# A change to a kernel

A Trainium2 kernel in Tile. Each change is traced through the code before it is run; then its result is given, and at the end why.

## The inputs

From the reference program:

~~~python
D_MODEL = 1024
BATCH = 1
SEQ = 512
DEPTH = 1
CHUNK = 64
ATT_HEADS = 8
HEAD_DIM = 64
ATT_WIDTH = ATT_HEADS * HEAD_DIM
LRU_WIDTH = D_MODEL - ATT_WIDTH
LRU_BLOCKS = 8
LRU_BLOCK_DIM = LRU_WIDTH // LRU_BLOCKS
CONV_WIDTH = 4
LRU_C = 8.0
Q_BLOCK = 128
N_GROUPS = 4
EXPERTS_PER_GROUP = 8
TOP_K_INNER = 2
D_EXPERT = 256
RMS_EPS = 1e-6
IN_SIZES = (ATT_WIDTH, ATT_WIDTH, ATT_WIDTH, ATT_HEADS, LRU_WIDTH, LRU_WIDTH)
IN_COLS = sum(IN_SIZES)
kernel_name = 'hymba_fox_rglru_hmoe_block'
_drawn_inputs = setup_inputs
def setup_inputs(seed: int = 0) -> dict:
    key = jax.random.key(seed)
    ks = jax.random.split(key, 24)
    nrm = jax.random.normal
    L, D, G, E, F = DEPTH, D_MODEL, N_GROUPS, EXPERTS_PER_GROUP, D_EXPERT
    a0 = jax.random.uniform(ks[10], (L, LRU_WIDTH), minval=0.9, maxval=0.999)
    sig = a0 ** (1.0 / LRU_C)
    lam = jnp.log(sig) - jnp.log1p(-sig)
    return {
        'x': nrm(ks[0], (BATCH, SEQ, D), jnp.float32),
        'mix_norm': 1.0 + 0.05 * nrm(ks[1], (L, D), jnp.float32),
        'w_in': nrm(ks[2], (L, D, IN_COLS), jnp.float32) * D ** -0.5,
        'b_forget': jnp.linspace(1.0, 6.0, ATT_HEADS, dtype=jnp.float32) + 0.1 * nrm(ks[3], (L, ATT_HEADS), jnp.float32),
        'conv_w': nrm(ks[4], (L, CONV_WIDTH, LRU_WIDTH), jnp.float32) * CONV_WIDTH ** -0.5,
        'conv_b': 0.02 * nrm(ks[5], (L, LRU_WIDTH), jnp.float32),
        'w_a': nrm(ks[6], (L, LRU_BLOCKS, LRU_BLOCK_DIM, LRU_BLOCK_DIM), jnp.float32) * LRU_BLOCK_DIM ** -0.5,
        'b_a': 0.02 * nrm(ks[7], (L, LRU_BLOCKS, LRU_BLOCK_DIM), jnp.float32),
        'w_x': nrm(ks[8], (L, LRU_BLOCKS, LRU_BLOCK_DIM, LRU_BLOCK_DIM), jnp.float32) * LRU_BLOCK_DIM ** -0.5,
        'b_x': 0.02 * nrm(ks[9], (L, LRU_BLOCKS, LRU_BLOCK_DIM), jnp.float32),
        'lru_lambda': lam,
        'w_out': nrm(ks[11], (L, D, D), jnp.float32) * D ** -0.5,
        'ffn_norm': 1.0 + 0.05 * nrm(ks[12], (L, D), jnp.float32),
        'w_group': nrm(ks[13], (L, D, G), jnp.float32) * D ** -0.5,
        'b_group': 0.01 * nrm(ks[14], (L, G), jnp.float32),
        'w_inner': nrm(ks[15], (L, G, D, E), jnp.float32) * D ** -0.5,
        'b_inner': 0.01 * nrm(ks[16], (L, G, E), jnp.float32),
        'w_gate': nrm(ks[17], (L, G, E, D, F), jnp.float32) * D ** -0.5,
        'w_up': nrm(ks[18], (L, G, E, D, F), jnp.float32) * D ** -0.5,
        'w_down': nrm(ks[19], (L, G, E, F, D), jnp.float32) * F ** -0.5,
        'final_norm': 1.0 + 0.05 * nrm(ks[20], (D,), jnp.float32),
    }
def setup_inputs(seed=0):
    import zlib
    import numpy as np
    out = dict(_drawn_inputs(seed))
    spreads = {}
    factors = {'b_a': 29.923, 'b_x': 6.488, 'b_group': 3.851, 'b_inner': 3.699}
    for name, (base, spread) in spreads.items():
        noise = np.random.default_rng([zlib.crc32(name.encode()), seed]).standard_normal(out[name].shape)
        drawn = base * np.exp(spread * noise) if base else spread * noise
        out[name] = __import__('jax').numpy.asarray(drawn.astype(out[name].dtype))
    for name, factor in factors.items():
        out[name] = (out[name] * factor).astype(out[name].dtype)
    return out
~~~

## The kernel

This version passes the check below. Parts that the changes do not touch are left out, as marked.

~~~python
from contextlib import ExitStack
import concourse.bass as bass
import concourse.tile as tile
from concourse import mybir
from concourse._compat import with_exitstack
from concourse.masks import make_identity
F32 = mybir.dt.float32
F32R = mybir.dt.float32r
BF16 = mybir.dt.bfloat16
F16 = mybir.dt.float16
I32 = mybir.dt.int32
AF = mybir.ActivationFunctionType
ALU = mybir.AluOpType
AX = mybir.AxisListType
PSUM = bass.MemoryType.PSUM
P = 128
D = 1024
T = 512
NT = T // P
KT = D // P
NH = 8
DH = 64
NG = 4
EG = 8
NE = NG * EG
NS = NE - EG
F = 256
CAP = 32
EPS = 1e-6
H2S = 2.0 ** 16
CS = 2.0 ** 15
C1 = 2.0 ** 11
NRING = 12
SLOT = 2080
NRING_M = 4
NRING_B = 2
# ... lines 37 to 43 stand in the diff
                 w_out, ffn_norm, w_group, b_group, w_inner, b_inner, w_gate, w_up, w_down, final_norm, out):
    nc = tc.nc
    def pool(name, bufs=1, **kw):
        return tc.alloc_tile_pool(name=name, bufs=bufs, reuse_waits="tile", **kw)
    pinned = [0]
    def pin(ins, level=1):
        if pinned[0] >= level:
            tc.keep_in_program_order(ins)
        return ins
    def mm(out_, lhsT, rhs, start, stop):
        pin(nc.tensor.matmul(out=out_, lhsT=lhsT, rhs=rhs, start=start, stop=stop))
    def mm3(out_, lhs, rhs, start, stop):
        (ah, al), (bh, bl) = lhs, rhs
        mm(out_, ah, bh, start, False)
        mm(out_, ah, bl, False, False)
        mm(out_, al, bh, False, stop)
    def tr(out_, in_, n=P):
        pin(nc.tensor.transpose(out=out_, in_=in_, identity=ident[0:n, 0:n]))
    def tt(out_, a, b, op):
        return pin(nc.vector.tensor_tensor(out=out_, in0=a, in1=b, op=op), 2)
    def ts(out_, a, s1, op0, s2=None, op1=ALU.bypass):
        pin(nc.vector.tensor_scalar(out=out_, in0=a, scalar1=s1, scalar2=s2, op0=op0, op1=op1), 2)
    def stt(out_, a, s, b, op0, op1):
        pin(nc.vector.scalar_tensor_tensor(out=out_, in0=a, scalar=s, in1=b, op0=op0, op1=op1), 2)
    def tt_copy(out_, a):
        pin(nc.vector.tensor_copy(out=out_, in_=a), 2)
    def act(out_, in_, func, **kw):
        pin(nc.scalar.activation(out=out_, in_=in_, func=func, **kw), 2)
    def split(hi, lo, src, eng=None):
        act(hi, src, AF.Copy)
        if eng is None:
            return tt(lo, src, hi.bitcast(F32), ALU.subtract)
        return eng.tensor_tensor(out=lo, in0=src, in1=hi.bitcast(F32), op=ALU.subtract)
    def load(out_, in_):
        return tc.keep_in_program_order(nc.sync.dma_start(out=out_, in_=in_))
    def newton(y, t, v):
        tt(t, y, y, ALU.mult)
        stt(t, t, -0.5, v, ALU.mult, ALU.mult)
        stt(y, t, 1.5, y, ALU.add, ALU.mult)
    def rsqrt(ssq, seed_act):
        shape = list(ssq.shape)
        v, y, t = (work.tile(shape, F32, name=f"rs_{i}", tag=f"rs_{i}{shape[1]}", bufs=2) for i in range(3))
        ts(v, ssq, 1.0 / D, ALU.mult, EPS, ALU.add)
        if seed_act:
            act(y, ssq, AF.Sqrt, scale=1.0 / D, bias=eps[:, 0:1])
            nc.vector.reciprocal(out=y, in_=y)
            newton(y, t, v)
        else:
            ts(y.bitcast(I32), v.bitcast(I32), -0.5, ALU.mult, float(0x5F3759DF), ALU.add)
            for _ in range(3):
                newton(y, t, v)
        return y
    def log1p_half(e, tag):
        shape = list(e.shape)
        s, s2, a = (work.tile(shape, F32, name=f"lp_{i}", tag=f"{tag}{i}") for i in range(3))
        ts(s, e, 2.0, ALU.add)
        nc.vector.reciprocal(out=s, in_=s)
# ... lines 101 to 107 left out
    def bc(ap, shape, axis):
        return ap.unsqueeze(axis).broadcast_to(list(shape))
    keep = pool("keep")
    small = pool("small", bufs=2)
    hold = pool("hold", bufs=3)
    work = pool("work")
    ring = pool("ring", bufs=NRING, side="right")
    attn = pool("attn", side="right")
    ps = pool("ps", space=PSUM)
    def psum(tag):
        return ps.tile([P, 512], F32, name="ps_" + tag, tag=tag, bufs={"mm": 2, "tr": 2, "lg": 3, "pv": 1}[tag])
    def slot(dt=F32):
        return ring.tile([P, SLOT], dt, name="slot", tag="slot")
# ... lines 121 to 124 left out
    def w4(name, shape=None, dt=F32):
        return work.tile(shape or [P, D], dt, name=name, tag="w4", bufs=2)
    def w2(name, shape=None, dt=F32):
        return work.tile(shape or [P, T], dt, name=name, tag="w2", bufs=6)
    def hold8():
        return hold.tile([P, 2048], F32R, name="hold8", tag="hold8")
    xs = keep.tile([P, NT, D], F32, name="xs")
# ... lines 132 to 159 left out
    ident = keep.tile([P, P], F32, name="ident")
# ... lines 161 to 167 left out
    def norm_x(t):
# ... lines 169 to 171 left out
        inv = rsqrt(ssq, True)
# ... lines 173 to 176 left out
    def transpose_h(t, h):
        for kk in range(2):
            pt = psum("tr")
# ... lines 180 to 216 left out
    for r0, n, src in ((0, 16, conv_w[0].rearrange("w (c p) -> (w c) p", p=P)),
                       (16, 4, conv_b[0].rearrange("(c p) -> c p", p=P)),
                       (20, 4, b_a[0].rearrange("(c b) j -> c (b j)", b=2)),
                       (24, 4, b_x[0].rearrange("(c b) j -> c (b j)", b=2)),
                       (28, 4, lru_lambda[0].rearrange("(c p) -> c p", p=P))):
# ... lines 222 to 256 left out
    iota1 = keep.tile([P, CAP], F16, name="iota1")
    nc.gpsimd.tensor_copy(out=iota1, in_=iota_f)
    before = work.tile([P, EG, EG], BF16, name="before")
# ... lines 260 to 289 left out
    def run(gen):
        for _ in gen:
            pass
# ... lines 293 to 318 left out
        act(ti_, ti_, AF.Sqrt, scale=0.25)
# ... lines 320 to 331 left out
        act(g2, g2, AF.Tanh, scale=0.7978845608028654)
# ... lines 333 to 348 left out
    pt = psum("tr")
# ... lines 350 to 355 left out
    act(el, el, AF.Exp, scale=-1.0)
# ... lines 357 to 374 left out
    lf = work.tile([P, NT, NH], F32, name="lf", bufs=1)
# ... lines 376 to 379 left out
        act(ef, ef, AF.Exp, scale=-1.0)
# ... lines 381 to 383 left out
    def cumulate():
        pc = psum("lg")
# ... lines 386 to 391 left out
    def cumulate_q():
        pt = psum("tr")
# ... lines 394 to 418 left out
        for kk in range(2):
# ... lines 420 to 474 left out
        nc.vector.reduce_max(out=nb, in_=pl[:, 0:n], axis=AX.X, negate=True)
# ... lines 476 to 479 left out
    def normalize(qb, pe, sm):
        n = (qb + 1) * P
        nc.vector.reciprocal(out=sm, in_=sm)
        ts(pe[:, 0:n], pe[:, 0:n], sm[:, 0:1], ALU.mult)
    def transpose_p(qb, pe):
        n = (qb + 1) * P
        pt = psum("tr")
        for kt in range(qb + 1):
            tr(pt[:, kt * P:(kt + 1) * P], pe[:, kt * P:(kt + 1) * P])
        pT = w2("pT")
        act(pT[:, 0:n], pt[:, 0:n], AF.Copy)
        return pT
    pvs, oTs = {}, {}
    def weigh(qb, hp, pTs):
        if hp == 0:
            pvs[qb] = psum("pv")
        pv = pvs[qb]
        for kt in range(qb + 1):
            for hh in range(2):
                hd = hp * 2 + hh
                mm(pv[hh * DH:(hh + 1) * DH, hp * P:(hp + 1) * P], vv[:, kt, hd * DH:(hd + 1) * DH],
                   pTs[hh][:, kt * P:(kt + 1) * P], kt == 0, kt == qb)
        if hp == 3:
            oT = work.tile([P, 2, 4, P], F32R, name="oT", bufs=1)
            oTs[qb] = [oT[:, i] for i in range(2)]
            split(oTs[qb][0], oTs[qb][1], pv.rearrange("p (c t) -> p c t", t=P))
    def fill_att(qb):
        for n in range(2):
            yield from out_unit(lambda k: [o[:, k, :] for o in oTs[qb]], wa[n], qb, n)
    lg = work.tile([P, NT, NG + NE], F32, name="lg")
    pos1 = keep.tile([P, NT, NG, EG], F16, name="pos1")
    c16 = keep.tile([P, NT, NG, 3, EG], F16, name="c16")
    over = small.tile([P, 2], F32, name="over", bufs=1)
    cnt = [small.tile([P, NS], F32, name=f"cnt{i}", bufs=1) for i in range(2)]
    h2h, h2l, moe = [], [], []
    def fill_router(t):
        ssq = work.tile([P, 1], F32, name="ssq", bufs=2)
        x_kp = xs[:, t, :].rearrange("t (p k) -> t k p", k=KT)
        h2T = w4("h2T", [P, KT, P])
        act(h2T.rearrange("p k t -> p (k t)"), xs[:, t, :], AF.Square, accum_out=ssq)
        for kk in range(2):
            pt = psum("tr")
            for k in range(4):
                tr(pt[:, k * P:(k + 1) * P], x_kp[:, kk * 4 + k, :])
            if kk:
                act(h2T[:, 4:8, :], pt.rearrange("p (k t) -> p k t", t=P), AF.Copy)
            else:
                nc.vector.tensor_copy(out=h2T[:, 0:4, :], in_=pt.rearrange("p (k t) -> p k t", t=P))
        yield
        inv = rsqrt(ssq, False)
        yield
        pr = psum("tr")
        for k in range(KT):
# ... lines 533 to 539 stand in the diff
            h2h.extend([a[:, 0:D], a[:, D:]])
        if t == 0:
            c = hold.tile([P, 4 * D], F16, name="h2l", tag="hold8")
            h2l.extend([c[:, i * D:(i + 1) * D] for i in range(4)])
# ... lines 544 to 561 stand in the diff
        tt(c[:, :, :, 0], c[:, :, :, 0], bc(before[:, 0:n, 0:n], sh, 1), ALU.mult)
        pin(nc.vector.reduce_sum(out=r, in_=c.rearrange("p t e i f -> p t e (i f)"), axis=AX.X), 2)
    def route(hf):
# ... lines 565 to 586 stand in the diff
        mm(pr[:, 0:NE], stri, mf[:, 0, :], True, True)
        mm(pr[:, NE:2 * NE], onesb, mf[:, 0, :], True, False)
        mm(pr[:, NE:2 * NE], stri, mf[:, 1, :], False, True)
        pn = pr[:, 2 * NE:2 * NE + NS]
        mm(pn, onesb, mf[:, 0, EG:], True, False)
        mm(pn, onesb, mf[:, 1, EG:], False, True)
        if hf:
            tt(cnt[1], pn, cnt[0], ALU.add)
        else:
            tt_copy(cnt[0], pn)
        stt(pos1[:, tl], pr[:, 0:2 * NE].rearrange("p (t g e) -> p t g e", t=2, g=NG), 1.0, msk, ALU.add, ALU.mult)
# ... lines 598 to 621 stand in the diff
        stt(o1, o1, C1, cp[:, :, 1], ALU.mult, ALU.subtract)
        ts(cp[:, :, 2], o1, C1, ALU.mult)
        sh = [P, 2, NG, 3 * EG]
        tt(c16[:, tl].rearrange("p t g i e -> p t g (i e)"), bc(go, sh, 3),
           bc(cp.rearrange("p t i e -> p t (i e)"), sh, 2), ALU.mult)
        yield
    flex, urgent = [fill_gate(), fill_lru()], []
    def fill(units, n):
        while n and units:
            try:
                next(units[0])
                n -= 1
            except StopIteration:
                units.pop(0)
    def after(qb):
        yield from fill_att(qb)
        while lru_parts[0] < 8 + 2 * (qb + 1):
            fill(flex, 1)
        yield from fill_router(qb)
        if qb % 2:
            yield from route(qb // 2)
    items = [(qb, hd) for qb in range(NT) for hd in range(NH)]
    st = {}
    pairs = [(qb, hp) for qb in range(NT) for hp in range(4)]
    stage_q(*pairs[0])
    for i in range(len(items) + 3):
        if i >= PIN_FROM:
            pinned[0] = 1
# ... lines 650 to 655 left out
        if 0 <= i - 2 < len(items):
            st[i - 2].append(transpose_p(items[i - 2][0], st[i - 2][0]))
        if 0 <= i - 3 < len(items):
# ... lines 659 to 661 left out
            if hd == NH - 1 and qb < NT - 1:
                urgent.append(after(qb))
# ... lines 664 to 668 left out
    moe.append(pool("moe", bufs=2, side="right"))
    ident16 = moe[0].tile([P, P], F16, name="ident16", bufs=1)
    nc.gpsimd.tensor_copy(out=ident16, in_=ident)
    slotid = []
    bdm = moe[0].tile([P, 3, 4], F32, name="bdm", bufs=1)
# ... lines 674 to 680 left out
    slotid.append(moe[0].tile([P, NS // 4], F32, name="slotid", bufs=1))
# ... lines 682 to 685 left out
    ring_b = []
    def pst(tag):
        return psum({"gu": "mm", "gz": "lg", "y": "tr", "tr": "pv"}[tag])
    n_chunk = [0]
    first_load = []
    def chunk():
        i = n_chunk[0] % (NRING + NRING_M + NRING_B)
        n_chunk[0] += 1
        if i >= NRING + NRING_M:
            return ring_b[0].tile([P, 2048], F32, name="slot_b", tag="slot_b", bufs=NRING_B)
        if 8 <= i < 8 + NRING_M:
            return moe[0].tile([P, 2048], F32, name="slot_m", tag="slot_m", bufs=NRING_M)
# ... lines 698 to 700 left out
    def first_rank(g):
        return 0 if g == LIGHT else g * EG
# ... lines 703 to 705 left out
    def experts(g, q):
        if g == 0:
            return [slice(q * 4 + e, q * 4 + e + 1) for e in range(4)]
        r0 = first_rank(g) + q * 4
        lds, vals = nc.values_load_multi_w_load_instructions(
            ids[0][0:1, r0:r0 + 4], engines=[mybir.EngineType.SP], min_val=EG, max_val=NE - 1,
            skip_runtime_bounds_check_because="the ranks of the experts are a permutation, whatever the tokens")
        for ld in lds:
            tc.keep_in_program_order(ld)
        return [bass.ds(v, 1) for v in vals]
    def load_gate_up(ex, kc=2):
        gu = [[None] * 4 for _ in range(KT)]
        ec = 4 // kc
        for k in range(0, KT, kc):
            for e in range(0, 4, ec):
                w = chunk().rearrange("p (e u k f) -> p e u k f", e=ec, u=2, k=kc)
                for e2 in range(ec):
                    for u, src in ((0, wg_v), (1, wu_v)):
                        ld = load(w[:, e2, u], src[ex[e + e2]].rearrange("o p k f -> (o p) k f")[:, k:k + kc])
                        if not first_load:
                            first_load.append(ld)
                            tc.add_manual_dep(ld.ins, last_split[-1].ins.name,
                                              mybir.DependencyInfo(mybir.DependencyClass.NoSync,
                                                                   mybir.DependencyReason.SCHED_ONLY),
                                              reason="the slots go to the output weights first")
                for k2 in range(kc):
                    for e2 in range(ec):
                        gu[k + k2][e + e2] = w[:, e2, :, k2]
        return gu
    def load_down(ex, halves=False):
        dn = [[[], []] for _ in range(2)]
        if halves:
            for n in range(2):
                for j in range(2):
                    w = chunk().rearrange("p (e d) -> p e d", e=4)
                    for e in range(4):
                        load(w[:, e], wd_v[ex[e]].rearrange("o r d -> (o r) d")[j * P:(j + 1) * P, n * 512:(n + 1) * 512])
                        dn[n][j].append(w[:, e])
            return dn
        for j in range(2):
            for e in range(0, 4, 2):
                w = chunk().rearrange("p (e d) -> p e d", e=2)
                for e2 in range(2):
                    load(w[:, e2], wd_v[ex[e + e2]].rearrange("o r d -> (o r) d")[j * P:(j + 1) * P])
                    for n in range(2):
                        dn[n][j].append(w[:, e2, n * 512:(n + 1) * 512])
        return dn
    posp, rank1 = [], []
    def sort_parts():
        def y_tile(i, shape, dt):
            return ring_b[0].tile(shape, dt, name=f"srt{i}", tag=f"y{i}", bufs=2)
        io = iota1[:, 0:NS]
        sq2 = [P, NS, NS]
        key = y_tile(0, [P, NS], F32)
        cmp_ = y_tile(1, sq2, F16)
        stt(key, cnt[1], float(CAP), io, ALU.mult, ALU.add)
        tt(cmp_, bc(key, sq2, 1), bc(key, sq2, 2), ALU.is_le)
        rank1.append(moe[0].tile([P, NS], F32, name="rank1", bufs=1))
        pin(nc.vector.reduce_sum(out=rank1[0], in_=cmp_, axis=AX.X), 2)
        yield
        oh = y_tile(1, sq2, F16)
        tt(oh, bc(rank1[0], sq2, 1), bc(io, sq2, 2), ALU.is_equal)
        ex = y_tile(0, sq2, F16)
        tt(ex[0:1], oh[0:1], bc(io[0:1], [1, NS, NS], 1), ALU.mult)
        ids.append(moe[0].tile([1, NS], I32, name="ids", bufs=1))
        idf = moe[0].tile([1, NS], F32, name="idf", tag="cj", bufs=1)
        pin(nc.vector.reduce_sum(out=idf, in_=ex[0:1], axis=AX.X), 2)
        ts(ids[0], idf, float(EG - 1), ALU.add)
        yield
        light = cnt[0]
        stt(light, rank1[0], float(EG), cnt[0], ALU.is_le, ALU.mult)
        p1 = pos1.rearrange("p t g e -> p t (g e)")[:, :, EG:]
        more = y_tile(0, [P, 2, NS], F16)
        stt(more, p1[:, 2:4], 0.0, bc(light, [P, 2, NS], 1), ALU.is_gt, ALU.mult)
        tt(p1[:, 2:4], p1[:, 2:4], more, ALU.add)
        for hf in range(2):
            nc.vector.reduce_max(out=over[:, hf:hf + 1], in_=pos1[:, 2 * hf:2 * hf + 2].rearrange("p t g e -> p (t g e)"),
                                 axis=AX.X)
        posp.append(moe[0].tile([P, NT, NS], F16, name="posp", bufs=1))
        for r0 in range(0, NS, EG):
            sh = [P, NT, EG, NS]
            v = y_tile(0, sh, F16)
            tt(v, bc(p1, sh, 2), bc(oh[:, r0:r0 + EG], sh, 1), ALU.mult)
            with nc.allow_low_precision(reason="one number of a sum isn't zero"):
                pin(nc.vector.reduce_sum(out=posp[0][:, :, r0:r0 + EG], in_=v, axis=AX.X), 2)
            yield
    def place_of(g, t):
        return pos1[:, t, 0] if g == 0 else posp[0][:, t, first_rank(g):first_rank(g) + EG]
    def gather(g, hf):
        parts = gather_parts(g, hf)
# ... lines 796 to 802 stand in the diff
            s_[h] = moe[0].tile([P, 2, EG, CAP], F32R, name=f"s{h}", bufs=1)
            s16[h] = moe[0].tile([P, 2, EG, CAP], F16, name=f"s16{h}", bufs=1)
            for t in range(2):
                tt(s16[h][:, t], bc(iota1, [P, EG, CAP], 1), bc(place_of(g, 2 * h + t), [P, EG, CAP], 2), ALU.is_equal)
            for t in range(2):
                act(s_[h][:, t], s16[h][:, t], AF.Copy)
        yield s16
        xt = (ring_b if hf else moe)[0].tile([P, KT, EG, CAP], F32, name=f"xg{hf}", bufs=1)
        yield xt
# ... lines 812 to 824 stand in the diff
                tt(dst, src, bc(g8s[:, kk * 2:kk * 2 + 2], [P, 2, 256], 2), ALU.mult)
            yield
    def gate_up(pg, xt, gu, q, ks):
        for k in ks:
            for e in range(4):
                mm(pg[e * CAP:(e + 1) * CAP, :], xt[:, k, q * 4 + e, :],
                   gu[k][e], k == 0, k == KT - 1)
    def places(g, q, hfs, s16):
        n = NS * 3 if g else 12
        pt = pst("gz")
        pc = pst("tr")[:, 0:n] if len(hfs) > 1 else pt[:, 2 * P:2 * P + n]
        sq = [(2 * h + t, s16[h][:, t, q * 4:q * 4 + 4, :].rearrange("p e c -> p (e c)")) for h in hfs for t in range(2)]
        rows = [slice(e * CAP, (e + 1) * CAP) for e in range(4)]
        for i, (t, v) in enumerate(sq):
            for r in rows:
                mm(pt[r, i * P:(i + 1) * P], v[:, r], ident16, True, True)
        for i, (t, v) in enumerate(sq):
            c = c16[:, t, 1:].rearrange("p g i e -> p (g i e)") if g else c16[:, t, 0, :, q * 4:q * 4 + 4]
            for r in rows:
                mm(pc[r], v[:, r], c, i == 0, i == len(sq) - 1)
        sT = {}
        for i, h in enumerate(hfs):
            sT[h] = ring_b[0].tile([P, 2, P], F32R, name=f"sT{h}", bufs=1)
            act(sT[h], pt[:, 2 * i * P:2 * (i + 1) * P].rearrange("p (t s) -> p t s", t=2), AF.Copy)
        cw = moe[0].tile([P, 1], F32, name=f"cw{hfs[0]}")
        if g:
            sh = [P, NG - 1, 3, EG]
            cj = moe[0].tile(sh, F32, name="cj", bufs=1)
            r0 = first_rank(g) + q * 4
            for i in range(3):
                stt(cj[:, :, i], rank1[0].rearrange("p (g e) -> p g e", e=EG), slotid[0][:, r0 // 4:r0 // 4 + 1],
                    pc.rearrange("p (g i e) -> p g i e", i=3, e=EG)[:, :, i], ALU.is_equal, ALU.mult)
            cs = moe[0].tile([P, 3], F32, name="cs", bufs=1)
            nc.vector.reduce_sum(out=cs, in_=cj.rearrange("p g i e -> p i g e"), axis=AX.XY)
            tt(cs, cs, sc3, ALU.mult)
            nc.vector.reduce_sum(out=cw, in_=cs, axis=AX.X)
        else:
            cj = moe[0].tile([P, 3, 4], F32, name="cj", bufs=1)
            tt(cj, pc.rearrange("p (i e) -> p i e", i=3), bdm, ALU.mult)
            nc.vector.reduce_sum(out=cw, in_=cj, axis=AX.XY)
        return sT, cw
    def hidden(pg, cw):
        hg = moe[0].tile([P, F], F32, name="hg", bufs=1)
        act(hg, pg[:, 0:F], AF.Tanh, scale=0.5)
        stt(hg, hg, 1.0, pg[:, 0:F], ALU.add, ALU.mult)
        stt(hg, pg[:, F:2 * F], cw[:, 0:1], hg, ALU.mult, ALU.mult)
        return hg
    def hidden_T(hg, pt=None, c0=0):
        pt = pst("tr") if pt is None else pt
        for j in range(2):
            for e in range(4):
                mm(pt[e * CAP:(e + 1) * CAP, c0 + j * P:c0 + (j + 1) * P],
                   hg[:, j * P + e * CAP:j * P + (e + 1) * CAP], ident, True, True)
        hgT = moe[0].tile([P, 2, P], F32, name="hgT")
        tt_copy(hgT, pt[:, c0:c0 + 2 * P].rearrange("p (j s) -> p j s", j=2))
        return hgT
    def down_mm(py, hgT, dn, n, js=(0, 1)):
        for j in js:
            for e in range(4):
                mm(py[e * CAP:(e + 1) * CAP, :], hgT[:, j, e * CAP:(e + 1) * CAP], dn[n][j][e], j == 0, j == 1)
        return py
    def split_y(py):
        y = [ring_b[0].tile([P, 512], F32R, name=f"y{i}", bufs=2) for i in range(2)]
        split(y[0], y[1], py)
        return y
    def down(hgT, dn, n):
        return split_y(down_mm(pst("y"), hgT, dn, n))
    def scatter_to(pz, y, sT, start=True):
        for t in range(2):
            for i in range(2):
                mm(pz[t], sT[:, t, :], y[i], start and i == 0, i == 1)
    def scatter_mm(y, sT):
        pz = [pst("gz") for _ in range(2)]
        scatter_to(pz, y, sT)
        return pz
    def scatter_add(pz, t, n):
        sl = xs[:, t, n * 512:(n + 1) * 512]
        tt(sl, sl, pz, ALU.add)
    def scatter(y, sT, hf, n):
        pz = scatter_mm(y, sT)
        for t in range(2):
            scatter_add(pz[t], 2 * hf + t, n)
    out_v = out[0].rearrange("(t p) d -> p t d", p=P)
    def square_out(t, n, src):
        sl = slice(n * 512, (n + 1) * 512)
        act(yo[t][:, sl], src, AF.Square, accum_out=sso[t // 2][:, n, t % 2:t % 2 + 1])
        if n == 0:
            nc.gpsimd.tensor_tensor(out=yo[t][:, sl], in0=src, in1=gfin[:, sl], op=ALU.mult)
    def write_out(t, n, i1, src):
        sl = slice(n * 512, (n + 1) * 512)
        if n == 0:
            act(yo[t][:, sl], yo[t][:, sl], AF.Copy, scale=i1[:, t % 2:t % 2 + 1])
        else:
            stt(yo[t][:, sl], src, i1[:, t % 2:t % 2 + 1], gfin[:, sl], ALU.mult, ALU.mult)
        nc.sync.dma_start(out=out_v[:, t, sl], in_=yo[t][:, sl])
    fin = []
    def rsqrt_parts(hf):
        v, y, t = (fin[0][:, 4 + 3 * hf + i] for i in range(3))
        tt(t, sso[hf][:, 0], sso[hf][:, 1], ALU.add)
        act(y, t, AF.Sqrt, scale=1.0 / D, bias=eps[:, 0:1])
        ts(v, t, 1.0 / D, ALU.mult, EPS, ALU.add)
        yield y
        pin(nc.vector.reciprocal(out=y, in_=y), 2)
        yield
        tt(t, y, y, ALU.mult)
        yield
        stt(t, t, -0.5, v, ALU.mult, ALU.mult)
        yield
        stt(y, t, 1.5, y, ALU.add, ALU.mult)
# ... lines 934 to 940 stand in the diff
    r3 = fill_router(3)
    pg0 = pst("gu")
    next(g00)
    next(g00)
    next(r3)
    next(g00)
# ... lines 947 to 972 stand in the diff
        else:
            gu0(int(o[0]), int(o[1]))
    pinned[0] = 1
    held = []
    for i, (g, q) in enumerate(quads[:-1]):
        light = g == LIGHT
        pgs = [pg0, pg1] if i == 0 else [pst("gu") for _ in range(1 if light else 2)]
        def gu_k(hf, ks):
            gate_up(pgs[hf], sx[g, hf][1], gus[i], q, ks)
        def load_next():
            ex = experts(*quads[i + 1])
            gus[i + 1] = load_gate_up(ex, 4)
            dns[i + 1] = load_down(ex, i + 2 == len(quads))
        if light:
            gu_k(0, [0])
            held.pop()()
            gu_k(0, range(1, 5))
            sT, cw = places(g, q, (0, 1), sx[g, 0][0])
            gu_k(0, range(5, KT))
            hgT = hidden_T(hidden(pgs[0], cw))
            load_next()
            y0 = down(hgT, dns[i], 0)
            y1 = down(hgT, dns[i], 1)
            for hf in range(2):
                scatter(y0, sT[hf], hf, 0)
            def rest(y=y1, sT=sT):
                for hf in range(2):
                    scatter(y, sT[hf], hf, 1)
# ... lines 1001 to 1006 stand in the diff
                    gu_k(hf, [k])
                if k == 0:
                    held.pop()()
            gu_k(0, range(4, KT))
        sT0, cw0 = places(g, q, (0,), st_[0])
        hg0 = hidden(pgs[0], cw0)
        gu_k(1, range(4, KT - 1))
        hgT0 = hidden_T(hg0)
        gu_k(1, [KT - 1])
        sT1, cw1 = places(g, q, (1,), st_[1])
        hg1 = hidden(pgs[1], cw1)
        load_next()
        if q == 1:
            sx[g + 1, 0] = gather(g + 1, 0)
        y00 = down(hgT0, dns[i], 0)
        hgT1 = hidden_T(hg1)
        y01 = down(hgT0, dns[i], 1)
        py10 = down_mm(pst("y"), hgT1, dns[i], 0)
        scatter(y00, sT0[0], 0, 0)
        scatter(y01, sT0[0], 0, 1)
        if q == 1 and g + 1 != LIGHT:
            sx[g + 1, 1] = gather(g + 1, 1)
        y10 = split_y(py10)
        y11 = down(hgT1, dns[i], 1)
        def rest(y10=y10, y11=y11, sT=sT1[1]):
            scatter(y10, sT, 1, 0)
            scatter(y11, sT, 1, 1)
# ... lines 1034 to 1043 stand in the diff
        if k == 0:
# ... lines 1045 to 1052 stand in the diff
    fin.append(moe[0].tile([P, 10, 2], F32, name="fin", tag="rank1", bufs=1))
    sso = [fin[0][:, 2 * hf:2 * hf + 2] for hf in range(2)]
    pinned[0] = 2
# ... lines 1056 to 1104 stand in the diff
        pps = pool("pps", bufs=2, space=PSUM)
        h2T = [slot()[:, 0:4 * T].rearrange("p (k t) -> p k t", t=T) for _ in range(2)]
        for t in range(NT):
            hf_ = slot()[:, 0:D].rearrange("p (k d) -> p k d", d=P)
            tt(hf_, kd(h2h[t]).bitcast(F32), kd(h2l[t]), ALU.add)
            for k in range(KT):
                pt = pps.tile([P, 512], F32, name="pt")
                tr(pt[:, 0:P], hf_[:, k, :])
                ts(h2T[k // 4][:, k % 4, t * P:(t + 1) * P], pt[:, 0:P], g8s[:, k:k + 1], ALU.mult)
        wj_v = w_down[0].rearrange("g e (j p) d -> (g e) p j d", p=P)
        ov_v = slot()[:, 0:NT * NE].rearrange("p (t e) -> p t e", e=NE)
        c_v = [c16[:, :, :, i, :].rearrange("p t g e -> p (t g) e") for i in range(3)]
        ov3 = ov_v.rearrange("p t (g e) -> p (t g) e", e=EG)
        ts(ov3, c_v[2], 1.0 / C1, ALU.mult)
        for i in (1, 0):
            tt(ov3, ov3, c_v[i], ALU.add)
            ts(ov3, ov3, 1.0 / (C1 if i else CS), ALU.mult)
        stt(ov3, pos1.rearrange("p t g e -> p (t g) e"), float(CAP), ov3, ALU.is_gt, ALU.mult)
        w = [slot()[:, 0:2048].rearrange("p (k f) -> p k f", f=F) for _ in range(2)]
        wdn = slot()[:, 0:2048].rearrange("p (j d) -> p j d", d=D)
        hT_ = slot()[:, 0:2 * T].rearrange("p (j t) -> p j t", t=T)
        with tc.For_i(0, NE, 1) as e:
            for dst, src in ((w[0], wg_v), (w[1], wu_v), (wdn, wj_v)):
                nc.sync.dma_start(out=dst, in_=src[bass.ds(e, 1)].rearrange("o p a b -> (o p) a b"))
            for j in range(2):
                pp = [pps.tile([P, 512], F32, name=f"pp{i}", bufs=1) for i in range(2)]
                for i in range(2):
                    for k in range(KT):
                        mm(pp[i], w[i][:, k, j * P:(j + 1) * P], h2T[k // 4][:, k % 4, :], k == 0, k == KT - 1)
                act(hT_[:, j, :], pp[0], AF.Tanh, scale=0.5)
                stt(hT_[:, j, :], hT_[:, j, :], 1.0, pp[0], ALU.add, ALU.mult)
                stt(hT_[:, j, :], pp[1], 0.5, hT_[:, j, :], ALU.mult, ALU.mult)
            for t in range(NT):
                for n in range(2):
                    py = pps.tile([P, 512], F32, name="pyd")
                    for j in range(2):
                        mm(py, hT_[:, j, t * P:(t + 1) * P], wdn[:, j, n * 512:(n + 1) * 512], j == 0, j == 1)
                    sl = xs[:, t, n * 512:(n + 1) * 512]
                    stt(sl, py, ov_v[:, t, bass.ds(e, 1)], sl, ALU.mult, ALU.add)
        gfin = slot()[:, 0:D]
        nc.sync.dma_start(out=gfin, in_=final_norm.partition_broadcast(P))
        for hf in range(2):
            for t in range(2 * hf, 2 * hf + 2):
                for n in range(2):
                    square_out(t, n, xs[:, t, n * 512:(n + 1) * 512])
            nn = rsqrt_parts(hf)
            ii = next(nn)
            run(nn)
            for t in range(2 * hf, 2 * hf + 2):
                for n in range(2):
                    write_out(t, n, ii, xs[:, t, n * 512:(n + 1) * 512])
        pps.release()
    ring_b[0].release()
    moe[0].release()
# ... lines 1159 to 1163 left out
_OUT = ((1, T, D), 'float32')
def kernel(**inputs):
# ... lines 1166 to 1174 left out
    shape, dtype = _OUT
# ... lines 1176 to 1180 left out
~~~

## The check

Each version is built for the chip and then run in the instruction-level simulator with its race detector on. The run must end, and the outputs must be finite and agree with the reference within bounds. A version can fail by a data race, a semaphore race, a deadlock, NaN or inf, wrong values, a read of memory that it has not written, or a refusal by the build. The simulator fills memory that was never written with NaN and refuses most reads of bytes that still belong to an earlier tile. Tile gives a tile its slot at its first write; tiles of one tag take their slots in the order in which the code first writes them, while other ready work may be reordered; a deadlock over slots is found when the kernel is built.

## Change 1, to the kernel above

~~~diff
--- before.py
+++ after.py
@@ -37,7 +37,7 @@
 FLEX = "22222213311010010100010001034021512"
 URGENT = "00010000000212103031111211002103020"
 PIN_FROM = 28
-FIRST = "00 01 02 03 rank 04 05 weights sort gather sort 06 10 11 gather sort 12 gather sort 07 13 gather sort"
+FIRST = "00 01 02 03 04 05 rank 06 07 gather gather 10 11 sort gather 12 13 weights gather"
 LOG1P = [1.0 / (2 * k + 1) for k in range(1, 8)]
 @with_exitstack
 def block_kernel(ctx, tc, x, mix_norm, w_in, b_forget, conv_w, conv_b, w_a, b_a, w_x, b_x, lru_lambda,
@@ -533,7 +533,7 @@
             mm(pr[:, 0:NG + NE], h2T[:, k, :], wr[:, k, :], k == 0, k == KT - 1)
         stt(lg[:, t, :], pr[:, 0:NG + NE], inv[:, 0:1], br, ALU.mult, ALU.add)
         yield
-        invs = work.tile([P, 1], F32, name="invs", bufs=2)
+        invs = (moe[0] if t == 3 else work).tile([P, 1], F32, name="invs", bufs=1 if t == 3 else 2)
         ts(invs, inv, H2S, ALU.mult)
         if t % 2 == 0:
             a = hold8()
@@ -544,18 +544,13 @@
         hi, lo = kd(h2h[t]), kd(h2l[t])
         act(hi, x_kp, AF.Copy, scale=invs[:, 0:1])
         if t == 3:
-            v = kd(w4("h2s"))
-            act(v, x_kp, AF.Copy, scale=invs[:, 0:1])
-            nc.gpsimd.tensor_tensor(out=lo, in0=v, in1=hi.bitcast(F32), op=ALU.subtract)
-        else:
-            stt(lo, x_kp, invs[:, 0:1], hi.bitcast(F32), ALU.mult, ALU.subtract)
+            yield
+        stt(lo, x_kp, invs[:, 0:1], hi.bitcast(F32), ALU.mult, ALU.subtract)
         yield
     def kd(ap):
         return ap.rearrange("p (k d) -> p k d", d=P)
-    def rt(n, name, tag=None):
-        return work.tile([P, 2, n], F32, name=name, tag=tag or name, bufs=1)
-    def ranks(r, v, n):
-        c = work.tile([P, 2, n, 2, n], BF16, name="cmp", tag="si", bufs=1)
+    def ranks(r, v, n, two_bytes):
+        c = two_bytes([P, 2, n, 2, n], BF16, "cmp")
         sh = [P, 2, n, n]
         for i, op in ((0, ALU.is_equal), (1, ALU.is_gt)):
             tt(c[:, :, :, i], bc(v, sh, 2), bc(v, sh, 3), op)
@@ -565,22 +560,35 @@
         tl = slice(2 * hf, 2 * hf + 2)
         s4d = [P, 2, NG, EG]
         lgg = lg[:, tl, 0:NG]
-        go = rt(NG, "go")
-        il, o1, o2 = (rt(EG, name, f"lf{i}") for i, name in enumerate(("il", "o1", "o2")))
-        mg, m1, m2, gw = (rt(1, name) for name in ("mg", "m1", "m2", "gw"))
-        ranks(go, lgg, NG)
-        yield
-        si = work.tile(s4d, F32, name="si", bufs=1)
+        def two_bytes(shape, dt, name):
+            if hf:
+                return moe[0].tile(shape, dt, name=name, tag="hgT", bufs=2)
+            return work.tile(shape, dt, name=name, tag="msk" if name == "msk" else "si", bufs=1)
+        small_ = moe[0].tile([P, 136], F32, name="rt", tag="hg", bufs=1) if hf else work.tile([P, 136], F32, name="rt", bufs=1)
+        at = [0]
+        def rt(n):
+            at[0] += 2 * n
+            return small_[:, at[0] - 2 * n:at[0]].rearrange("p (t n) -> p t n", t=2)
+        go = rt(NG)
+        il, o1, o2 = (rt(EG) for _ in range(3))
+        mg, m1, m2, gw = (rt(1) for _ in range(4))
+        eg = rt(NG)
+        si = rt(NE).rearrange("p t (g e) -> p t g e", e=EG)
+        ranks(go, lgg, NG, two_bytes)
+        yield
         for t in range(2):
             stt(si[:, t], bc(go[:, t], [P, NG, EG], 2), 0.0,
                 lg[:, 2 * hf + t, NG:].rearrange("p (g e) -> p g e", e=EG), ALU.is_equal, ALU.mult)
         pin(nc.vector.reduce_sum(out=il, in_=si.rearrange("p t g e -> p t e g"), axis=AX.X), 2)
         ts(go, go, 0.0, ALU.is_equal)
-        ranks(o1, il, EG)
-        yield
-        msk = work.tile(s4d, BF16, name="msk", bufs=1)
+        ranks(o1, il, EG, two_bytes)
+        yield
+        msk = two_bytes(s4d, BF16, "msk")
         for t in range(2):
             stt(msk[:, t], bc(o1[:, t], [P, NG, EG], 1), 2.0, bc(go[:, t], [P, NG, EG], 2), ALU.is_lt, ALU.mult)
+        pin(nc.vector.reduce_max(out=mg, in_=lgg, axis=AX.X), 2)
+        tt(eg, lgg, mg.broadcast_to([P, 2, NG]), ALU.subtract)
+        act(eg, eg, AF.Exp)
         yield
         pr = psum("tr")
         mf = msk.rearrange("p t g e -> p t (g e)")
@@ -598,24 +606,20 @@
         yield
         ts(o2, o1, 1.0, ALU.is_equal)
         ts(o1, o1, 0.0, ALU.is_equal)
-        nc.vector.reduce_max(out=m1, in_=il, axis=AX.X)
+        pin(nc.vector.reduce_max(out=m1, in_=il, axis=AX.X), 2)
         tt(il, il, o2, ALU.mult)
-        nc.vector.reduce_sum(out=m2, in_=il, axis=AX.X)
-        nc.vector.reduce_max(out=mg, in_=lgg, axis=AX.X)
-        eg = rt(NG, "eg")
-        tt(eg, lgg, mg.broadcast_to([P, 2, NG]), ALU.subtract)
-        act(eg, eg, AF.Exp)
-        nc.vector.reduce_sum(out=gw, in_=eg, axis=AX.X)
+        pin(nc.vector.reduce_sum(out=m2, in_=il, axis=AX.X), 2)
+        pin(nc.vector.reduce_sum(out=gw, in_=eg, axis=AX.X), 2)
         tt(m2, m2, m1, ALU.subtract)
         act(m2, m2, AF.Exp)
         ts(m1, m2, 1.0, ALU.add)
         tt(m1, m1, gw, ALU.mult)
-        nc.vector.reciprocal(out=m1, in_=m1)
+        pin(nc.vector.reciprocal(out=m1, in_=m1), 2)
         tt(m2, m2, m1, ALU.mult)
         tt(o1, o1, m1.broadcast_to([P, 2, EG]), ALU.mult)
         tt(o2, o2, m2.broadcast_to([P, 2, EG]), ALU.mult)
         tt(o1, o1, o2, ALU.add)
-        cp = work.tile([P, 2, 3, EG], F16, name="cp", tag="si", bufs=1)
+        cp = two_bytes([P, 2, 3, EG], F16, "cp")
         ts(cp[:, :, 0], o1, CS, ALU.mult)
         stt(o1, o1, CS, cp[:, :, 0], ALU.mult, ALU.subtract)
         ts(cp[:, :, 1], o1, C1, ALU.mult)
@@ -796,7 +800,7 @@
         got = next(parts), next(parts)
         run(parts)
         return got
-    def gather_parts(g, hf):
+    def gather_parts(g, hf, by_act=False):
         hfs = (0, 1) if g == LIGHT else (hf,)
         s16, s_ = {}, {}
         for h in hfs:
@@ -812,13 +816,13 @@
         for kk in range(4):
             pg = pst("gz")
             for k in range(2):
-                terms = [(h, t, i) for h in hfs for t in range(2) for i in range(2)]
+                terms = [(h, t, i) for h in hfs for t in range(2) for i in ((0, 1), (1, 0))[t]]
                 for h, t, i in terms:
                     mm(pg[:, k * 256:(k + 1) * 256], kd((h2l, h2h)[i][2 * h + t])[:, kk * 2 + k, :],
                        (s16, s_)[i][h][:, t].rearrange("p e c -> p (e c)"), (h, t, i) == terms[0], (h, t, i) == terms[-1])
             dst = xt[:, kk * 2:kk * 2 + 2].rearrange("p k e c -> p k (e c)")
             src = pg.rearrange("p (k s) -> p k s", k=2)
-            if kk % 2:
+            if kk % 2 or by_act:
                 for k in range(2):
                     act(dst[:, k], src[:, k], AF.Copy, scale=g8s[:, kk * 2 + k:kk * 2 + k + 1])
             else:
@@ -934,7 +938,7 @@
         yield
     pinned[0] = 1
     gus, dns = {}, {}
-    gus[0] = load_gate_up(experts(0, 0), 4)
+    gus[0] = load_gate_up(experts(0, 0), 2)
     run(fill_att(3))
     g00 = gather_parts(0, 0)
     sx = {(0, 0): (next(g00), next(g00))}
@@ -947,26 +951,29 @@
     next(r3)
     next(g00)
     next(r3)
+    pinned[0] = 2
     r1 = route(1)
+    next(r3)
     for _ in range(3):
         next(r1)
-    run(r3)
     pg1 = pst("gu")
     def gu0(hf, *ks):
         gate_up((pg0, pg1)[hf], sx[0, hf][1], gus[0], 0, ks)
-    g01 = gather_parts(0, 1)
+    g01 = gather_parts(0, 1, True)
     for o in FIRST.split():
         if o == "rank":
             next(r1)
             s01 = next(g01)
-        elif o == "weights":
-            run(r1)
+            run(r3)
             work.release()
             ring_b.append(pool("ring_b"))
             dns[0] = load_down(experts(0, 0))
             sx[0, 1] = s01, next(g01)
+        elif o == "weights":
+            run(r1)
+        elif o == "sort":
             srt = sort_parts()
-        elif o == "sort":
+            next(srt)
             next(srt)
         elif o == "gather":
             next(g01)
@@ -1001,6 +1008,17 @@
             held.append(rest)
             continue
         st_ = [sx[g, hf][0] for hf in range(2)]
+        if i == 1:
+            run(srt)
+            ovf = small.tile([P, 1], F32, name="ovf", bufs=1)
+            ones_ = small.tile([P, 1], F32, name="ones_", bufs=1)
+            nc.vector.memset(ones_, 1.0)
+            tt(ovf, over[:, 0:1], over[:, 1:2], ALU.max)
+            ts(ovf, ovf, float(CAP), ALU.is_gt)
+            pt = pst("tr")
+            mm(pt[0:1, 0:1], ovf, ones_, True, True)
+            ovi = small.tile([1, 1], I32, name="ovi", bufs=1)
+            nc.vector.tensor_copy(out=ovi, in_=pt[0:1, 0:1])
         if i:
             for k in range(4):
                 for hf in range(2):
@@ -1034,10 +1052,6 @@
         held.append(rest)
     i, (g, q) = len(quads) - 1, quads[-1]
     h0, h1 = slice(0, 512), slice(512, D)
-    pz = []
-    def place_x(t, tag):
-        pz.append(psum(tag))
-        mm(pz[t], ident, xs[:, t, h1], True, False)
     pg = pst("gu")
     for k in range(KT):
         gate_up(pg, sx[g, 0][1], gus[i], q, [k])
@@ -1045,8 +1059,6 @@
             held.pop()()
         if k == 2:
             sT, cw = places(g, q, (0, 1), sx[g, 0][0])
-        if k >= 4:
-            place_x(k - 4, "pv" if k == 7 else "lg")
     gfin = ring_b[0].tile([P, D], F32, name="gfin", tag="xg1", bufs=1)
     nc.sync.dma_start(out=gfin, in_=final_norm.partition_broadcast(P))
     yo = [slot()[:, 0:D] for _ in range(NT)]
@@ -1056,49 +1068,46 @@
     hg = hidden(pg, cw)
     act(warm, eps, AF.Sqrt)
     hgT = hidden_T(hg, psum("tr"))
-    py = psum("mm")
-    down_mm(py, hgT, dns[i], 0, [0])
-    down_mm(py, hgT, dns[i], 0, [1])
-    y0 = split_y(py)
-    pa = [psum("mm"), psum("tr")]
+    py0 = psum("mm")
+    down_mm(py0, hgT, dns[i], 0, [0])
+    down_mm(py0, hgT, dns[i], 0, [1])
+    y0 = split_y(py0)
+    py1 = psum("tr")
+    down_mm(py1, hgT, dns[i], 1, [0])
+    pa, pb = ([psum("lg"), psum(tag)] for tag in ("lg", "mm"))
     scatter_to(pa, y0, sT[0])
     for t in range(2):
         scatter_add(pa[t], t, 0)
-    pb = [psum("mm"), psum("tr")]
     scatter_to(pb, y0, sT[1])
     for t in range(2):
         square_out(t, 0, xs[:, t, h0])
     for t in range(2):
         scatter_add(pb[t], 2 + t, 0)
+    down_mm(py1, hgT, dns[i], 1, [1])
+    y1 = split_y(py1)
     for t in range(2, 4):
         square_out(t, 0, xs[:, t, h0])
-    py = psum("mm")
-    down_mm(py, hgT, dns[i], 1, [0])
-    down_mm(py, hgT, dns[i], 1, [1])
-    y1 = split_y(py)
-    rs = [rsqrt_parts(hf) for hf in range(2)]
-    for hf in range(2):
-        scatter_to(pz[2 * hf:2 * hf + 2], y1, sT[hf], False)
-        for t in range(2 * hf, 2 * hf + 2):
-            square_out(t, 1, pz[t])
-    for hf in range(2):
-        inv = next(rs[hf])
-        run(rs[hf])
-        for t in range(2 * hf, 2 * hf + 2):
-            write_out(t, 1, inv, pz[t])
-            write_out(t, 0, inv, None)
+    pc, pd = ([psum("lg"), psum(tag)] for tag in ("mm", "tr"))
+    scatter_to(pc, y1, sT[0])
+    scatter_to(pd, y1, sT[1])
+    n0, n1 = (rsqrt_parts(hf) for hf in range(2))
+    for t in range(2):
+        scatter_add(pc[t], t, 1)
+        square_out(t, 1, xs[:, t, h1])
+    for t in range(2):
+        scatter_add(pd[t], 2 + t, 1)
+    i0 = next(n0)
+    run(n0)
+    for t in range(2, 4):
+        square_out(t, 1, xs[:, t, h1])
+    write_out(0, 1, i0, xs[:, 0, h1])
+    i1 = next(n1)
+    run(n1)
     for t in range(NT):
-        act(xs[:, t, h1], pz[t], AF.Copy)
+        if t:
+            write_out(t, 1, (i0, i1)[t // 2], xs[:, t, h1])
+        write_out(t, 0, (i0, i1)[t // 2], None)
     pinned[0] = 0
-    ovf = small.tile([P, 1], F32, name="ovf", bufs=1)
-    ones_ = small.tile([P, 1], F32, name="ones_", bufs=1)
-    nc.vector.memset(ones_, 1.0)
-    tt(ovf, over[:, 0:1], over[:, 1:2], ALU.max)
-    ts(ovf, ovf, float(CAP), ALU.is_gt)
-    pt = pst("tr")
-    mm(pt[0:1, 0:1], ovf, ones_, True, True)
-    ovi = small.tile([1, 1], I32, name="ovi", bufs=1)
-    nc.vector.tensor_copy(out=ovi, in_=pt[0:1, 0:1])
     ps.release()
     n_over = nc.values_load(ovi[0:1, 0:1], min_val=0, max_val=P)
     with tc.If(n_over > 0):
~~~

### Trace

1. The hunks, in order.
 - `FIRST`: new order; one `rank`, one `sort`, one `weights`, four `gather`.
 - `fill_router`: `invs` for t = 3 moves to `moe[0]`; the tile `h2s` and its GpSimd subtract go; one more `yield` for t = 3.
 - `ranks`/`route`: for hf = 1 the small tiles become slices of one `[P, 136]` tile under tag `hg` of `moe[0]`; `cmp`, `msk`, `cp` go to tag `hgT`, 2 slots. The group softmax's max, subtract and Exp move ahead of the third `yield`.
 - `gather_parts`: flag `by_act`; term order swapped for t = 1.
 - First weights: `kc` 4 becomes 2.
 - Prologue: `pinned[0] = 2`, a fourth `next(r3)`; `run(r3)`, `work.release()`, `ring_b` and `load_down` move under `rank`; `run(r1)` under `weights`; `sort` takes two steps of `sort_parts`.
 - Quad loop: at `i == 1`, `run(srt)` and the overflow count (tiles `ovf`, `ones_`, `ovi`, PSUM tag `pv`).
 - Tail: `place_x` goes; the last scatters use `lg`, `mm`, `tr` and add into `xs`; the old overflow count goes.

2. `route` slice arithmetic: `rt(n)` takes 2n columns. `go` 8, three of 16 make 56, four of 2 make 64, `eg` 8 makes 72, `si` 64 makes 136. This equals the tile's width, so no slice overlaps or overruns.

3. Does `r1` touch `work` after its release? `lg` and `before` live in `work`. `route` yields after the first `ranks`, after the second, after `msk`, after `pos1`, and at the end. Three steps come first, and `rank` takes the fourth. What remains reads `o1`, `il`, `eg` and `go`, writes `cp` and `c16`; `reduce_max(out=mg, in_=lgg...)` now sits in the third step. For hf = 1 these are in `moe[0]` and `keep`. `run(r3)` stands before `work.release()`. The suspicion closes.

4. Is `lg` for t = 3 written before `route(1)` reads it? The r3 steps are transposes, `rsqrt`, then `lg`; three have run before `r1` starts. The fourth writes `invs` and `hi`; `lo` comes with `run(r3)` under `rank`. The first `gather` that multiplies `h2l[3]` comes later in the code. `s01 = next(g01)` needs only `pos1`, written by the fourth r1 step just before. Closed.

5. Tag `hgT`: first `cmp` (2·4·2·4·2 = 128 B), second `cmp` 512 B, `msk` 128 B, `cp` 96 B, in two slots. `msk` takes the first `cmp`'s slot and `cp` the second's; each earlier tile has had its last reader in code order before. `hg` is next wanted by `hidden` in the loop, after `weights` ran r1 to its end. Both close.

6. `load_gate_up(..., 2)`: ec = 2, four k steps by two e steps make 8 chunks of 2·2·2·256 = 2048 columns, the same count as with kc = 4. `gu[k + k2][e + e2] = w[:, e2, :, k2]` indexes match the loads. Closed.

7. `gather_parts`: `terms[0]` still starts and `terms[-1]` still stops, each operand pair is chosen by the same `i`. The `by_act` path is the existing scaled Copy per k. Closed.

8. `sort_parts` has five yields: `rank1`, `ids`, and one for each r0 in 0, 8, 16. Formerly five `sort` items consumed them before the quad loop. Now `sort` does two, so the section from `light = cnt[0]` on runs by `run(srt)` at `i == 1`. `ids` is ready for `load_next()` at i = 1, and `posp` precedes `gather(g + 1, 0)`, so the values are traced in time.

9. What slots does that late section need? `more = y_tile(0, [P, 2, NS], F16)` is `ring_b[0].tile(..., tag=f"y{i}", bufs=2)`, thus tag `y0`. `split_y` makes `ring_b[0].tile([P, 512], F32R, name=f"y{i}", bufs=2)`, with no tag; its name serves as tag, as `tag="rank1"` for `fin` and `tag="xg1"` for `gfin` reuse tiles named so. Both draw on the two slots of `y0`.

10. By hand, the first writes of `y0`, slots A and B:
 - `sort`: `key` A, `ex` B; both are done before the loop.
 - i = 0 (not light, since `sx[0, 0]` and `sx[0, 1]` are separate halves): `y00` A, `y01` B. `scatter(y00, sT0[0], 0, 0)` and `scatter(y01, sT0[0], 0, 1)` free both.
 - `y10` A, `y11` B. Their only readers are in `rest`, which is put in `held` and not run in i = 0.
 - i = 1: `run(srt)` is traced at once, and `more` is the next `y0` tile. It needs the release of `y10` or `y11`.

11. When do the readers of `y10` and `y11` come? In `if i:`, at `if k == 0: held.pop()()`, below the new block. Could the scheduler hoist those scatters while `more` waits? `run(srt)` by itself is Vector work at `pinned[0] = 1`, where `tt` and `stt` (level 2) are free to be reordered, so a late sort alone might wait without harm.

12. The new block also has a matmul: `mm(pt[0:1, 0:1], ovf, ones_, True, True)`. `mm` pins at level 1, and `pinned[0] = 1` was set ahead of the loop, so `tc.keep_in_program_order` keeps it ahead of the pinned matmuls of `rest`. Its operand: `ovf` comes from `over`, `over[:, 1:2]` from `reduce_max` of `pos1[:, 2:4]`, and those columns are rewritten by `tt(p1[:, 2:4], p1[:, 2:4], more, ALU.add)`. So the matmul waits for `more`.

13. The circle is therefore: overflow matmul waits for `over`; `over` for `more`; `more` for a slot of `y0`; the slot for the `rest` scatters of i = 0; those for the overflow matmul in front of them in the kept TensorE order. A third slot would be needed and `bufs=2` gives none. Data values play no part, so this happens on every build. The `v = y_tile(0, sh, F16)` tiles that follow need the same slots.

14. Is there a way out through a different order of first writes? Tiles of one tag are first written in code order, so `more` cannot pass `y10` or `y11`; passing them would be the only escape, besides running `rest` early. The finding stands.

15. Remaining places. Tail PSUM: `lg` sequence pa0, pa1, pb0, pc0, pd0 over 3 slots, each reused after its `scatter_add`; `tr` holds hidden_T's tile, `py1`, then pd1; `mm` holds `py0`, pb1, pc1. Each has earlier readers to free it. `ovi` in `small` is written before `values_load`. The GpSimd multiply in `square_out` now reads `xs`, not PSUM, and only for n = 0; GpSimd has no PSUM access per the PSUM page of the Trainium skill, so this is legal.

16. Weighing: all other places close on the printed lines. The slot cycle on `y0` through the pinned overflow matmul is certain and is met while the kernel is built, before any value is computed. Its one unseen support is that an untagged tile takes its name as tag, which the reuse of `rank1` and `xg1` bears out. The forecast is a deadlock over slots.

Verdict before the run: it deadlocks (chance of passing: 5 in 100).

### Result

The version deadlocked.

~~~text
DeadlockException: Deadlock detected!
Tile srt0_2997 (needed by I-2998, InstTensorScalarPtr from kernel.py::67) is waiting for a slot of tag 'y0' of pool 'ring_b' (bufs=2); all of that tag's slots are held by y0_2977, y0_2990.
Tile y1_2991 (needed by I-2993, InstTensorTensor from kernel.py::63) is waiting for a slot of tag 'y1' (without tag= or offset=, a tile's tag is its name) of pool 'ring_b' (bufs=2); all of that tag's slots are held by srt1_2738, y1_2978.
Tile slot_3193 (needed by I-3194, InstDMACopy from kernel.py::78) is waiting for a slot of tag 'slot' (without tag= or offset=, a tile's tag is its name) of pool 'ring' (bufs=12); all of that tag's slots are held by slot_2879, slot_2882, slot_2885, slot_2888, slot_2897, slot_2900, slot_2903, slot_2906, slot_2909, slot_2912, slot_3175, slot_3178.
If the tiles on a line above must be live at the same time, raise bufs= for their tag or give some of them another tag.
  line 1186, in kernel: with tile.TileContext(nc) as tc:
~~~

## Trying a fix

Step 13 found the circle: `srt0_2997` is `more`; `y0_2977` and `y0_2990` are `y10` and `y11`. The second line adds that `oh` (`srt1_2738`) halves `y1`, so `y1_2991` also awaits `rest`. The overflow matmul must follow `held.pop()()`.

~~~diff
--- before.py
+++ after.py
@@ -1009,4 +1009,11 @@
             continue
         st_ = [sx[g, hf][0] for hf in range(2)]
+        if i:
+            for k in range(4):
+                for hf in range(2):
+                    gu_k(hf, [k])
+                if k == 0:
+                    held.pop()()
+            gu_k(0, range(4, KT))
         if i == 1:
             run(srt)
@@ -1020,11 +1027,4 @@
             ovi = small.tile([1, 1], I32, name="ovi", bufs=1)
             nc.vector.tensor_copy(out=ovi, in_=pt[0:1, 0:1])
-        if i:
-            for k in range(4):
-                for hf in range(2):
-                    gu_k(hf, [k])
-                if k == 0:
-                    held.pop()()
-            gu_k(0, range(4, KT))
         sT0, cw0 = places(g, q, (0,), st_[0])
         hg0 = hidden(pgs[0], cw0)
~~~

With the block after the held scatters, `y10` releases `y0` and `y1` slots without the overflow matmul; `y11` then completes, and `more` and the three `v` tiles proceed. `oh` is released before the next `split_y` needs both `y1` slots. `posp` still precedes `gather(g + 1, 0)`, and no space is added. The remaining risk is a fault in the prologue or tail that the deadlock hid; their slot orders appear sound, so passing is likely. Chance of passing: 82 in 100.

The patched version passed the check.

The run confirms that the build no longer deadlocks and that the outputs agree; the patched version was not run on a chip. The patch cures the fault: the freeing scatters now stand ahead of the overflow matmul. Given up is the block's place before the gate and up matmuls of quad 1; right behind the `k == 0` step would have sufficed for the circle. The change's other hunks were tested only together, so none is proven alone.

## Why change 1 failed

The deciding rule starts from what the section on the check states: tiles of one tag are first written in code order. A slot is free again only after the last use of its tile. A kept TensorE order must not put a matmul that needs the new tile ahead of the matmuls that free the slot.

Before the change, five `sort` items ran `sort_parts` to its last yield before the first quad held any `y` tile back in `rest`. The overflow count came after the last scatters. Neither could wait for a deferred reader.

On a chip. The build stops while the instructions are being ordered, so no program exists and nothing reaches a chip.

The trace in hindsight. Steps 11 to 13, on the slot order listed in step 10, decided it and hold: `y10` and `y11` keep both slots, and the overflow matmul stands ahead of `rest`. The patched version moves that block as it is, and passes.

Step 15 is false in "The GpSimd multiply in `square_out` now reads `xs`, not PSUM": it read `xs` before, since the unchanged calls pass `xs[:, t, h0]` for n = 0 and `pz[t]` went only with n = 1.

Step 10 is false in "Their only readers are in `rest`": the subtract in `split` reads each `y0` tile too, as `hi`. For `y11` that subtract, I-2993, was itself still waiting for a slot of `y1`.

Step 9 follows only `y0`; the message adds `y1`, where `oh` also kept a slot. The assumption in steps 9 and 16, that an untagged tile's tag is its name, is settled by the message's own words.

To carry over. When work that takes slots of a tag is moved ahead of deferred readers of that tag, count the slots still held, and check whether an instruction kept in program order puts the freeing reads behind the new tile.
